# Start-up loads, first-head projection and score placement in the retention layer

A Trainium2 kernel in Tile, reviewed for correctness before it was run.

## The reference

~~~python
import jax
import jax.numpy as jnp
from jax import lax
import numpy as np
D_MODEL = 2048
BATCH = 1
SEQ = 256
DEPTH = 2
N_A_LAYERS = DEPTH // 2
N_B_LAYERS = DEPTH - N_A_LAYERS
RMS_EPS = 1e-6
RET_HEADS = 8
RET_QK_DIM = D_MODEL // RET_HEADS
RET_V_DIM = 2 * RET_QK_DIM
RET_CHUNK = 128
ROPE_BASE = 10000.0
RET_PROJ = 2 * RET_HEADS * RET_QK_DIM + 2 * RET_HEADS * RET_V_DIM
NSA_Q_HEADS = 16
NSA_KV_HEADS = 4
NSA_GROUP = NSA_Q_HEADS // NSA_KV_HEADS
NSA_HEAD_DIM = 128
N_BRANCH = 3
CMP_BLOCK = 32
CMP_STRIDE = 16
CMP_HIDDEN = 256
SLC_BLOCK = 64
SLC_TOPK = 16
WIN = 512
NSA_Q_BLOCK = 64
CMP_RATIO = CMP_BLOCK // CMP_STRIDE
SLC_RATIO = SLC_BLOCK // CMP_STRIDE
NSA_Q_PROJ = NSA_Q_HEADS * NSA_HEAD_DIM + N_BRANCH * NSA_Q_HEADS
NSA_KV_PROJ = 2 * N_BRANCH * NSA_KV_HEADS * NSA_HEAD_DIM
NEG = -1e30
SEL_FORCE = 1e30
D_FF = 4096
CONV_W = 3
kernel_name = "retention_nsa_yoco_convffn"
def rmsnorm(x, gain):
    xf = x.astype(jnp.float32)
    y = xf * lax.rsqrt(jnp.mean(xf * xf, axis=-1, keepdims=True) + RMS_EPS)
    return (y * gain.astype(jnp.float32)).astype(x.dtype)
def rotary(x, pos):
    half = x.shape[-1] // 2
    freqs = ROPE_BASE ** (-jnp.arange(half, dtype=jnp.float32) / half)
    ang = pos[:, None] * freqs[None, :]
    cos = jnp.cos(ang)[None, :, None, :]
    sin = jnp.sin(ang)[None, :, None, :]
    x1 = x[..., :half].astype(jnp.float32)
    x2 = x[..., half:].astype(jnp.float32)
    return jnp.concatenate([x1 * cos - x2 * sin, x1 * sin + x2 * cos], axis=-1).astype(x.dtype)
def retention(xn, w_in, gn_gain, w_out):
    B, S, _ = xn.shape
    H, dk, dv, C = RET_HEADS, RET_QK_DIM, RET_V_DIM, RET_CHUNK
    nC = S // C
    proj = xn @ w_in
    q, k, v, g = jnp.split(proj, [H * dk, 2 * H * dk, 2 * H * dk + H * dv], axis=-1)
    pos = jnp.arange(S, dtype=jnp.float32)
    q = rotary(q.reshape(B, S, H, dk), pos)
    k = rotary(k.reshape(B, S, H, dk), pos) * (dk ** -0.5)
    v = v.reshape(B, S, H, dv)
    def chunks(t):
        return t.reshape(B, nC, C, H, t.shape[-1]).transpose(0, 3, 1, 2, 4)
    qc, kc, vc = chunks(q), chunks(k), chunks(v)
    log_gamma = jnp.log(1.0 - 2.0 ** (-5.0 - jnp.arange(H, dtype=jnp.float32)))
    idx = jnp.arange(C, dtype=jnp.float32)
    diff = idx[:, None] - idx[None, :]
    decay_in = jnp.where(diff >= 0, jnp.exp(jnp.maximum(diff, 0.0)[None] * log_gamma[:, None, None]), 0.0)
    scores = jnp.einsum('bhnqd,bhnkd->bhnqk', qc, kc) * decay_in[None, :, None]
    inner = jnp.einsum('bhnqk,bhnke->bhnqe', scores, vc)
    q_decay = jnp.exp((idx[None, :] + 1.0) * log_gamma[:, None])
    k_decay = jnp.exp((C - 1.0 - idx[None, :]) * log_gamma[:, None])
    chunk_decay = jnp.exp(C * log_gamma)
    def step(state, inp):
        q_i, k_i, v_i = inp
        cross = jnp.einsum('bhqd,bhde->bhqe', q_i, state) * q_decay[None, :, :, None]
        state = state * chunk_decay[None, :, None, None] + jnp.einsum(
            'bhkd,bhke->bhde', k_i * k_decay[None, :, :, None], v_i)
        return state, cross
    state0 = jnp.zeros((B, H, dk, dv), jnp.float32)
    xs = (qc.transpose(2, 0, 1, 3, 4), kc.transpose(2, 0, 1, 3, 4), vc.transpose(2, 0, 1, 3, 4))
    _, cross = lax.scan(step, state0, xs)
    out = inner + cross.transpose(1, 2, 0, 3, 4)
    out = out.transpose(0, 2, 3, 1, 4).reshape(B, S, H, dv).astype(jnp.float32)
    mu = jnp.mean(out, axis=-1, keepdims=True)
    var = jnp.mean(jnp.square(out - mu), axis=-1, keepdims=True)
    out = ((out - mu) * lax.rsqrt(var + RMS_EPS)).reshape(B, S, H * dv) * gn_gain.astype(jnp.float32)
    y = jax.nn.silu(g.astype(jnp.float32)) * out
    return y.astype(xn.dtype) @ w_out
def conv_ffn(xn, w_in, conv_w, conv_b, w_out):
    S = xn.shape[1]
    u = xn @ w_in
    up = jnp.pad(u, ((0, 0), (CONV_W - 1, 0), (0, 0)))
    c = conv_b
    for tap in range(CONV_W):
        c = c + up[:, tap:tap + S] * conv_w[tap]
    a, b = jnp.split(c, 2, axis=-1)
    return (jax.nn.silu(a) * b) @ w_out
def compress_blocks(t, pe, w1, w2):
    B, S, H, d = t.shape
    n = S // CMP_STRIDE
    n_cmp = n - CMP_RATIO + 1
    ch = t.reshape(B, n, CMP_STRIDE, H, d)
    blocks = jnp.concatenate([ch[:, r:r + n_cmp] for r in range(CMP_RATIO)], axis=2)
    blocks = blocks + pe[None, None, :, None, :]
    blocks = blocks.transpose(0, 1, 3, 2, 4).reshape(B, n_cmp, H, CMP_BLOCK * d)
    return jax.nn.gelu(blocks @ w1) @ w2
def nsa_shared_kv(hn, w_kv, cmp_pe_k, cmp_w1_k, cmp_w2_k, cmp_pe_v, cmp_w1_v, cmp_w2_v):
    B, S, _ = hn.shape
    kv = (hn @ w_kv).reshape(B, S, 2 * N_BRANCH, NSA_KV_HEADS, NSA_HEAD_DIM)
    k_cmp = compress_blocks(kv[:, :, 0], cmp_pe_k, cmp_w1_k, cmp_w2_k)
    v_cmp = compress_blocks(kv[:, :, 1], cmp_pe_v, cmp_w1_v, cmp_w2_v)
    return (k_cmp, v_cmp, kv[:, :, 2], kv[:, :, 3], kv[:, :, 4], kv[:, :, 5])
def nsa_attention(xn, w_q, w_o, k_cmp, v_cmp, k_slc, v_slc, k_win, v_win):
    B, S, _ = xn.shape
    Hkv, G, d, Qb = NSA_KV_HEADS, NSA_GROUP, NSA_HEAD_DIM, NSA_Q_BLOCK
    proj = xn @ w_q
    q = proj[..., :NSA_Q_HEADS * d].reshape(B, S, Hkv, G, d) * (d ** -0.5)
    gates = jax.nn.sigmoid(proj[..., NSA_Q_HEADS * d:].astype(jnp.float32)).reshape(B, S, Hkv, G, N_BRANCH)
    n_cmp = k_cmp.shape[1]
    n_sel = S // SLC_BLOCK
    top_k = min(SLC_TOPK, n_sel)
    cmp_end = jnp.arange(n_cmp) * CMP_STRIDE + CMP_BLOCK - 1
    ks_blk = k_slc.reshape(B, n_sel, SLC_BLOCK, Hkv, d).transpose(0, 3, 1, 2, 4)
    vs_blk = v_slc.reshape(B, n_sel, SLC_BLOCK, Hkv, d).transpose(0, 3, 1, 2, 4)
    kw_pad = jnp.pad(k_win, ((0, 0), (WIN, 0), (0, 0), (0, 0)))
    vw_pad = jnp.pad(v_win, ((0, 0), (WIN, 0), (0, 0), (0, 0)))
    bi = jnp.arange(B)[:, None, None, None]
    hi = jnp.arange(Hkv)[None, None, :, None]
    j_sel = jnp.arange(n_sel)
    def block(start):
        qb = lax.dynamic_slice_in_dim(q, start, Qb, axis=1)
        gb = lax.dynamic_slice_in_dim(gates, start, Qb, axis=1)
        t = start + jnp.arange(Qb)
        s = jnp.einsum('bqhgd,bchd->bhgqc', qb, k_cmp).astype(jnp.float32)
        m_cmp = cmp_end[None, :] <= t[:, None]
        p_cmp = jax.nn.softmax(jnp.where(m_cmp, s, NEG), axis=-1) * m_cmp
        o_cmp = jnp.einsum('bhgqc,bchd->bqhgd', p_cmp.astype(v_cmp.dtype), v_cmp)
        imp = p_cmp.sum(axis=2)
        imp = jnp.pad(imp, ((0, 0), (0, 0), (0, 0), (CMP_RATIO - 1, CMP_RATIO - 1)))
        p_slc = imp[..., 0:SLC_RATIO * n_sel:SLC_RATIO]
        for r in range(1, SLC_RATIO + CMP_RATIO - 1):
            p_slc = p_slc + imp[..., r:r + SLC_RATIO * n_sel:SLC_RATIO]
        cur = t // SLC_BLOCK
        forced = (j_sel[None, :] == 0) | (j_sel[None, :] == cur[:, None]) | (j_sel[None, :] == cur[:, None] - 1)
        valid = j_sel[None, :] <= cur[:, None]
        sel_score = jnp.where(forced, SEL_FORCE, jnp.where(valid, p_slc, NEG))
        _, idx = lax.top_k(sel_score.transpose(0, 2, 1, 3), top_k)
        kg = ks_blk[bi, hi, idx].reshape(B, Qb, Hkv, top_k * SLC_BLOCK, d)
        vg = vs_blk[bi, hi, idx].reshape(B, Qb, Hkv, top_k * SLC_BLOCK, d)
        tok = (idx[..., None] * SLC_BLOCK + jnp.arange(SLC_BLOCK)).reshape(B, Qb, Hkv, top_k * SLC_BLOCK)
        m_slc = (tok <= t[None, :, None, None])[:, :, :, None, :]
        s = jnp.einsum('bqhgd,bqhkd->bqhgk', qb, kg).astype(jnp.float32)
        p = jax.nn.softmax(jnp.where(m_slc, s, NEG), axis=-1)
        o_slc = jnp.einsum('bqhgk,bqhkd->bqhgd', p.astype(vg.dtype), vg)
        kw = lax.dynamic_slice_in_dim(kw_pad, start, WIN + Qb, axis=1)
        vw = lax.dynamic_slice_in_dim(vw_pad, start, WIN + Qb, axis=1)
        pos = start - WIN + jnp.arange(WIN + Qb)
        m_win = (pos[None, :] <= t[:, None]) & (pos[None, :] > t[:, None] - WIN) & (pos[None, :] >= 0)
        s = jnp.einsum('bqhgd,bkhd->bhgqk', qb, kw).astype(jnp.float32)
        p = jax.nn.softmax(jnp.where(m_win, s, NEG), axis=-1)
        o_win = jnp.einsum('bhgqk,bkhd->bqhgd', p.astype(vw.dtype), vw)
        o = gb[..., 0:1] * o_cmp + gb[..., 1:2] * o_slc + gb[..., 2:3] * o_win
        return o.astype(xn.dtype)
    starts = jnp.arange(S // Qb) * Qb
    out = lax.map(block, starts)
    out = out.transpose(1, 0, 2, 3, 4, 5).reshape(B, S, NSA_Q_HEADS * d)
    return out @ w_o
def setup_inputs(seed: int = 0) -> dict:
    key = jax.random.key(seed)
    ks = jax.random.split(key, 24)
    f32 = jnp.float32
    d = NSA_HEAD_DIM
    def nrm(k, shape, scale):
        return jax.random.normal(k, shape, f32) * scale
    return {
        "x": nrm(ks[0], (BATCH, SEQ, D_MODEL), 1.0),
        "norm_mix_gain": 1.0 + nrm(ks[1], (DEPTH, D_MODEL), 0.02),
        "norm_ffn_gain": 1.0 + nrm(ks[2], (DEPTH, D_MODEL), 0.02),
        "ret_w_in": nrm(ks[3], (N_A_LAYERS, D_MODEL, RET_PROJ), D_MODEL ** -0.5),
        "ret_gn_gain": 1.0 + nrm(ks[4], (N_A_LAYERS, RET_HEADS * RET_V_DIM), 0.02),
        "ret_w_out": nrm(ks[5], (N_A_LAYERS, RET_HEADS * RET_V_DIM, D_MODEL), (RET_HEADS * RET_V_DIM) ** -0.5),
        "nsa_kv_norm_gain": 1.0 + nrm(ks[6], (D_MODEL,), 0.02),
        "nsa_w_kv": nrm(ks[7], (D_MODEL, NSA_KV_PROJ), D_MODEL ** -0.5),
        "cmp_pe_k": nrm(ks[8], (CMP_BLOCK, d), 0.1),
        "cmp_w1_k": nrm(ks[9], (CMP_BLOCK * d, CMP_HIDDEN), (CMP_BLOCK * d) ** -0.5),
        "cmp_w2_k": nrm(ks[10], (CMP_HIDDEN, d), CMP_HIDDEN ** -0.5),
        "cmp_pe_v": nrm(ks[11], (CMP_BLOCK, d), 0.1),
        "cmp_w1_v": nrm(ks[12], (CMP_BLOCK * d, CMP_HIDDEN), (CMP_BLOCK * d) ** -0.5),
        "cmp_w2_v": nrm(ks[13], (CMP_HIDDEN, d), CMP_HIDDEN ** -0.5),
        "nsa_w_q": nrm(ks[14], (N_B_LAYERS, D_MODEL, NSA_Q_PROJ), D_MODEL ** -0.5),
        "nsa_w_o": nrm(ks[15], (N_B_LAYERS, NSA_Q_HEADS * d, D_MODEL), (NSA_Q_HEADS * d) ** -0.5),
        "ffn_w_in": nrm(ks[16], (DEPTH, D_MODEL, 2 * D_FF), D_MODEL ** -0.5),
        "ffn_conv_w": nrm(ks[17], (DEPTH, CONV_W, 2 * D_FF), CONV_W ** -0.5),
        "ffn_conv_b": nrm(ks[18], (DEPTH, 2 * D_FF), 0.01),
        "ffn_w_out": nrm(ks[19], (DEPTH, D_FF, D_MODEL), D_FF ** -0.5),
        "final_norm_gain": 1.0 + nrm(ks[20], (D_MODEL,), 0.02),
    }
def reference(x, norm_mix_gain, norm_ffn_gain, ret_w_in, ret_gn_gain, ret_w_out, nsa_kv_norm_gain, nsa_w_kv,
              cmp_pe_k, cmp_w1_k, cmp_w2_k, cmp_pe_v, cmp_w1_v, cmp_w2_v, nsa_w_q, nsa_w_o,
              ffn_w_in, ffn_conv_w, ffn_conv_b, ffn_w_out, final_norm_gain):
    h = x
    shared = None
    for layer in range(DEPTH):
        xn = rmsnorm(h, norm_mix_gain[layer])
        if layer < N_A_LAYERS:
            h = h + retention(xn, ret_w_in[layer], ret_gn_gain[layer], ret_w_out[layer])
        else:
            if layer == N_A_LAYERS:
                shared = nsa_shared_kv(rmsnorm(h, nsa_kv_norm_gain), nsa_w_kv, cmp_pe_k, cmp_w1_k, cmp_w2_k,
                                       cmp_pe_v, cmp_w1_v, cmp_w2_v)
            b = layer - N_A_LAYERS
            h = h + nsa_attention(xn, nsa_w_q[b], nsa_w_o[b], *shared)
        h = h + conv_ffn(rmsnorm(h, norm_ffn_gain[layer]), ffn_w_in[layer], ffn_conv_w[layer],
                         ffn_conv_b[layer], ffn_w_out[layer])
    return rmsnorm(h, final_norm_gain)
_drawn_inputs = setup_inputs
def setup_inputs(seed=0):
    import zlib
    import numpy as np
    out = dict(_drawn_inputs(seed))
    spreads = {}
    factors = {'norm_ffn_gain': 3.004,
     'ret_gn_gain': 4.51,
     'nsa_kv_norm_gain': 8.0,
     'cmp_pe_k': 8.0,
     'ffn_conv_b': 6.211,
     'final_norm_gain': 8.21,
     'cmp_pe_v': 8.0}
    for name, (base, spread) in spreads.items():
        noise = np.random.default_rng([zlib.crc32(name.encode()), seed]).standard_normal(out[name].shape)
        drawn = base * np.exp(spread * noise) if base else spread * noise
        out[name] = jnp.asarray(drawn.astype(out[name].dtype))
    for name, factor in factors.items():
        out[name] = (out[name] * factor).astype(out[name].dtype)
    return out
~~~

## The kernel before

This version passed the check below.

Parts that the change does not touch are left out, as marked.

~~~python
from collections import deque
from contextlib import ExitStack
import numpy as np
import concourse.bass as bass
import concourse.tile as tile
from concourse import mybir
from concourse._compat import with_exitstack
F32 = mybir.dt.float32
F32R = mybir.dt.float32r
AF = mybir.ActivationFunctionType
ALU = mybir.AluOpType
AX = mybir.AxisListType
PSUM = bass.MemoryType.PSUM
P = 128
S = 256
D = 2048
KT = D // P
EPS = 1e-6
RH = 8
QH = 16
HKV = 4
NC_CMP = 15
DFF = 4096
NEG = -1e30
RAW = 3
HALVES = 3
AHEAD = 2
CA = {}
CB = {}
# ... lines 30 to 35 left out
NA = _columns(CA, [("mix0", 16), ("ident", 128)])
NB = _columns(CB, [
# ... lines 38 to 41 left out
CM = {}
NM = _columns(CM, [("pek", 32), ("pev", 32), ("w2k", 256), ("w2v", 256)])
def chunk_order():
# ... lines 45 to 47 left out
    for h in range(RH):
        for j in range(4 if h == 0 else 0, 12):
            yield from both("wA", h, j)
    for m, k in [(0, 0), (1, 0), (0, 1), (1, 1)] + [(m, k) for m in range(2, KT) for k in range(2)]:
        yield from both("wO", m, k)
    for l in range(2):
        if l == 1:
            w1 = [(("w1", b, ch), half) for b in range(2) for ch in range(4) for half in range(2)]
            for n, (b, h) in enumerate((b, h) for b in (0, 2, 1, 3) for h in range(HKV)):
                yield ("wKV", b * 4 + h), 0
# ... lines 58 to 65 left out
            for h in range(QH):
                yield from both("wQ", h)
            for m in range(KT):
                yield from both("wo", m)
        for j in range(DFF // P):
            for ab in range(2):
                yield from both(f"wF{l}", j, ab)
        for m in range(KT):
            for k in range(2):
                yield from both(f"wG{l}", m, k)
@with_exitstack
def decoder(ctx: ExitStack, tc: tile.TileContext, i, out, upto=99, dbg=None):
    nc = tc.nc
    V, A, G, T = nc.vector, nc.scalar, nc.gpsimd, nc.tensor
    cpool = ctx.enter_context(tc.tile_pool(name="cpool", bufs=1))
    wpool = ctx.enter_context(tc.tile_pool(name="wpool", bufs=1))
    apool = ctx.enter_context(tc.tile_pool(name="apool", bufs=1))
    tpool = ctx.enter_context(tc.tile_pool(name="tpool", bufs=1))
    psj = ctx.enter_context(tc.tile_pool(name="psj", bufs=4, space=PSUM))
    psa = ctx.enter_context(tc.tile_pool(name="psa", bufs=4, space=PSUM))
    ca = cpool.tile([P, NA], F32, name="ca")
    cb = cpool.tile([P, NB], F32, name="cb")
    tables = [(ca, CA), (cb, CB)]
    def c(name, lo=0, n=None):
        t, tab = next(x for x in tables if name in x[1])
        a, b = tab[name]
        return t[:, a + lo:(b if n is None else a + lo + n)]
    nc.sync.dma_start(ca[:, :16], i["ca"][:, :16])
    ident = c("ident")
    ones = cpool.tile([P, 1], F32, name="ones")
    V.memset(ones, 1.0)
    mhalf = cpool.tile([P, 2], F32, name="mhalf")
    A.activation(mhalf, ones.to_broadcast([P, 2]), AF.Copy, scale=-0.5)
    def psum_j(name):
        return psj.tile([P, 512], F32, tag="pj", name=name)
    def psum_a(name):
        return psa.tile([P, 512], F32, tag="pa", name=name)
    def split(src, name, n=1024):
        hi = wpool.tile([P, 1024], F32R, tag="wh", bufs=HALVES, name=f"h_{name}")
        lo = wpool.tile([P, 1024], F32R, tag="wl", bufs=HALVES, name=f"l_{name}")
        A.activation(hi[:, :n], src, AF.Copy)
        V.tensor_tensor(lo[:, :n], src, hi[:, :n].bitcast(F32), op=ALU.subtract)
        return hi, lo
    plan = chunk_order()
    held, loaded, ready = {}, deque(), deque()
    def load_ahead():
        while len({key for key, _ in loaded}) < RAW:
            unit = next(plan, None)
            if unit is None:
                return
            key = unit[0]
            if unit[1] == 0:
                src = i[key[0]]
                for k in key[1:]:
                    src = src[k]
                held[key] = wpool.tile([P, 2048], F32, tag="raw", bufs=RAW,
                                       name="r_" + "_".join(str(k) for k in key))[:, :src.shape[-1]]
                nc.sync.dma_start(held[key], src)
            loaded.append(unit)
    def split_ahead(n):
# ... lines 126 to 132 left out
    def weights(*key):
        for half in range(1 if key[0] == "wGate" else 2):
            split_ahead(AHEAD)
            unit, parts_ = ready.popleft()
            assert unit == (key, half)
            yield parts_
    def act(name):
        return apool.tile([P, KT, 2, S], F32R, tag="act", bufs=3, name=name)
    def tmp(name, shape=(P, S), bufs=3):
        return tpool.tile(list(shape), F32, tag=f"t{name}", bufs=bufs, name=name)
    def halves(pool, src, tag, name, bufs):
        n = src.shape[-1]
        hi = pool.tile([P, n], F32R, tag=f"{tag}h", bufs=bufs, name=f"{name}_h")
        lo = pool.tile([P, n], F32R, tag=f"{tag}l", bufs=bufs, name=f"{name}_l")
        A.activation(hi, src, AF.Copy)
        V.tensor_tensor(lo, src, hi.bitcast(F32), op=ALU.subtract)
        return hi, lo
    def mm3(ps, a, b, start, stop):
        T.matmul(ps, a[0], b[0], start=start, stop=False)
        T.matmul(ps, a[1], b[0], start=False, stop=False)
        T.matmul(ps, a[0], b[1], start=False, stop=stop)
    def feat_high(ps, hi, ws, x, first):
        T.matmul(ps, hi[:, ws], x.rearrange("p a t -> p (a t)"), start=first, stop=False)
    def feat_low(ps, lo, ws, x, last):
        T.matmul(ps[:, S:], lo[:, ws], x[:, 0], start=False, stop=last)
    def feat(ps, hi, lo, xs, k0, n, between=None):
        ws = [slice(kk * P, (kk + 1) * P) for kk in range(8)]
        for kk in range(8):
            if between and k0 + kk in between[0]:
                between[1]()
            feat_high(ps, hi, ws[kk], xs[kk], k0 + kk == 0)
        for kk in range(8):
            feat_low(ps, lo, ws[kk], xs[kk], k0 + kk == n - 1)
    def proj_feat(xs, keys, name, between=None):
        ps = psum_j(f"pf_{name}")
        n = 16 * len(keys)
        k = 0
        for key in keys:
            for hi, lo in weights(*key):
                feat(ps, hi, lo, [xs[i // 16][:, i % 16] for i in range(k, k + 8)], k, n, between)
                k += 8
        return ps
    def proj_tok(xs, keys, name, between=None):
        ps = [psum_j(f"pt_{name}_{t}") for t in range(2)]
        k = 0
        for key in keys:
            for hi, lo in weights(*key):
                for kk in range(2):
                    if between and k in between[0]:
                        between[1]()
                    ws = slice(kk * 512, (kk + 1) * 512)
                    for t in range(2):
                        ts = slice(t * P, (t + 1) * P)
                        T.matmul(ps[t], xs[:, k, 0, ts], hi[:, ws], start=k == 0, stop=False)
                        T.matmul(ps[t], xs[:, k, 0, ts], lo[:, ws], start=False, stop=False)
                        T.matmul(ps[t], xs[:, k, 1, ts], hi[:, ws], start=False, stop=k == KT - 1)
                    k += 1
        return ps
    def merge(dst, ps, name):
        low = tmp("low", bufs=2)
        low = low[:ps.shape[0]]
        A.activation(low, ps[:, S:], AF.Copy)
        V.tensor_tensor(dst, ps[:, :S], low, op=ALU.add)
    def parts(xs, k, src, gain):
        A.activation(xs[:, k, 0], src, AF.Copy, scale=gain)
        V.scalar_tensor_tensor(xs[:, k, 1], src, gain, xs[:, k, 0].bitcast(F32),
                               op0=ALU.mult, op1=ALU.subtract)
    def norm_scales(ssum, name, done):
        ps = psum_a(f"ns_{name}")
        for t in range(2):
            for k, part in enumerate(ssum):
                T.matmul(ps[:, t:t + 1], part[:, t * P:(t + 1) * P], ones,
                         start=k == 0, stop=k == len(ssum) - 1)
        ms = tmp("ms", (P, 2), 2)
        V.tensor_scalar(ms, ps[:, :2], 1.0 / D, EPS, op0=ALU.mult, op1=ALU.add)
        col = cpool.tile([P, 2], F32, tag="rcol", bufs=2, name=f"rcol_{name}")
        G.tensor_tensor(col, ms, mhalf, op=ALU.pow)
        yield
        pr = psum_a(f"nr_{name}")
        for t in range(2):
            T.transpose(pr[:, t * P:(t + 1) * P], col[:, t:t + 1].to_broadcast([P, P]), ident)
        row = cpool.tile([P, S], F32, tag="rrow", bufs=2, name=f"rrow_{name}")
        A.activation(row, pr[:, :S], AF.Copy)
        done(col, row)
        yield
    xs = act("xs_ret")
    with tc.tile_pool(name="rpool", bufs=1) as rp:
        xr = act("xraw").rearrange("p k a t -> p (k a) t").bitcast(F32)
        first = [psum_j("pA0_0"), psum_j("pA0_1"), psum_a("pA0_2"), psum_a("pA0_3")]
        ssum = rp.tile([P, S], F32, name="ssum")
        rope = rp.tile([P, 2, S], F32, name="rope")
        raw = None
        for k0, k1 in ((0, 1), (1, 2), (2, 4), (4, 6), (6, 8), (8, 10), (10, 12), (12, 14), (14, 16)):
            if k0 % 4 == 0:
                raw = wpool.tile([P, 2048], F32, tag="raw", bufs=RAW, name=f"r_first{k0}")
            n = (k1 - k0) * P
            piece = raw[:, (k0 % 4) * 512:(k0 % 4) * 512 + 4 * n]
            nc.sync.dma_start(xr[:, k0:k1], i["xT"][:, k0:k1])
            nc.sync.dma_start(piece.rearrange("p (m c) -> p m c", m=4),
                              i["wA"][0, 0:4, :, k0 * P:k1 * P].rearrange("m p c -> p m c"))
            if k0 == 4:
                nc.sync.dma_start(ca[:, 16:], i["ca"][:, 16:])
                nc.sync.dma_start(rope, i["rope"])
            for k in range(k0, k1):
                parts(xs, k, xr[:, k], c("mix0", k, 1))
            hi, lo = split(piece, f"first{k0}", 4 * n)
            for m in range(4):
                for k in range(k0, k1):
                    feat_high(first[m], hi, slice(m * n + (k - k0) * P, m * n + (k - k0 + 1) * P), xs[:, k], k == 0)
            for m in range(4):
                for k in range(k0, k1):
                    feat_low(first[m], lo, slice(m * n + (k - k0) * P, m * n + (k - k0 + 1) * P), xs[:, k],
                             k == KT - 1)
        for k in range(KT):
            if k == 0:
                G.tensor_tensor(ssum, xr[:, k], xr[:, k], op=ALU.mult)
            else:
                sq = tmp("sq", bufs=2)
                G.tensor_tensor(sq, xr[:, k], xr[:, k], op=ALU.mult)
                G.tensor_tensor(ssum, ssum, sq, op=ALU.add)
        scales = []
        def scaled(col, row):
            scales.extend((col, row))
            for t in range(2):
                G.tensor_tensor(rope[:, t], rope[:, t], row, op=ALU.mult)
        norm = norm_scales((ssum,), "ret", scaled).__next__
        cosr, sinr = rope[:, 0:1], rope[:, 1:2]
        ys = [act("ys0"), act("ys1")]
        late = []
        def heads_end():
            for f in late:
                f()
            late.clear()
        for h in range(RH):
            raws = []
            for w in range(2):
                raw = rp.tile([P, 2, S], F32, tag="raw", bufs=2, name=f"raw{h}_{w}")
                for m in range(2):
                    ps = (first[2 * w + m] if h == 0 else
                          proj_feat([xs], [("wA", h, 2 * w + m)], f"A{h}_{w}_{m}"))
                    merge(raw[:, m], ps, "qk")
                    if m == 1:
                        heads_end()
                raws.append(raw)
            pv = proj_tok(xs, [("wA", h, 4 + ch) for ch in range(4)], f"v{h}", ((8, 13), norm) if h == 0 else None)
            dec = rp.tile([P, 384], F32, tag="dec", bufs=2, name=f"dec{h}")
            nc.sync.dma_start(dec, i["decay"][h])
            if h == 0:
                nc.sync.dma_start(cb, i["cb"])
            rcol = scales[0]
            rot = []
            for w, raw in enumerate(raws):
                t1 = rp.tile([P, 2, S], F32, tag="t1", name=f"t1_{h}_{w}")
                t2 = rp.tile([P, 2, S], F32, tag="t2", name=f"t2_{h}_{w}")
                G.tensor_tensor(t1, raw, cosr.to_broadcast([P, 2, S]), op=ALU.mult)
                V.tensor_tensor(t2, raw, sinr.to_broadcast([P, 2, S]), op=ALU.mult)
                ro = rp.tile([P, 2, S], F32, tag=f"rot{w}", name=f"rot{h}_{w}")
                V.tensor_tensor(ro[:, 0], t1[:, 0], t2[:, 1], op=ALU.subtract)
                V.tensor_tensor(ro[:, 1], t2[:, 0], t1[:, 1], op=ALU.add)
                rot.append(ro)
            qr, kr = rot
            v = []
            for t in range(2):
                vt = rp.tile([P, 512], F32, tag=f"t{1 + t}", name=f"v{h}_{t}")
                V.tensor_scalar(vt, pv[t], rcol[:, t:t + 1], None, op0=ALU.mult)
                v.append(halves(rp, vt, "v", f"v{h}_{t}", 2))
            pss = psum_a(f"sc{h}")
            for d in range(2):
                T.matmul(pss[:, 0:S], kr[:, d, 0:P], qr[:, d, :], start=d == 0, stop=d == 1)
            for d in range(2):
                T.matmul(pss[:, S:S + P], kr[:, d, P:S], qr[:, d, P:S], start=d == 0, stop=d == 1)
            sc = rp.tile([P, 384], F32, tag="sc", name=f"sc{h}")
            V.tensor_tensor(sc, pss[:, :384], dec, op=ALU.mult)
            sc = halves(rp, sc, "sc", f"sc{h}", 1)
            pg = proj_tok(xs, [("wA", h, 8 + ch) for ch in range(4)], f"g{h}")
            gt = []
            for t in range(2):
                g = rp.tile([P, 512], F32, tag="g", bufs=2, name=f"g{h}_{t}")
                A.activation(g, pg[t], AF.Silu, scale=rcol[:, t:t + 1])
                gt.append(g)
            y = []
            for t in range(2):
                po = psum_a(f"po{h}_{t}")
                mm3(po, [sc[a][:, t * P:(t + 1) * P] for a in range(2)], v[0], True, t == 0)
                if t == 1:
                    mm3(po, [sc[a][:, S:] for a in range(2)], v[1], False, True)
                st = tmp("st", (P, 6), 2)
                V.bn_stats(st, po)
                mv = tmp("mv", (P, 2), 2)
                V.bn_aggr(mv, st)
                ve = tmp("ve", (P, 1), 2)
                V.tensor_scalar(ve, mv[:, 1:2], EPS, None, op0=ALU.add)
                rs = tmp("rs", (P, 1), 2)
                G.tensor_tensor(rs, ve, mhalf[:, :1], op=ALU.pow)
                yt = rp.tile([P, 512], F32, tag="y", bufs=2, name=f"y{h}_{t}")
                V.tensor_scalar(yt, po, mv[:, 0:1], rs, op0=ALU.subtract, op1=ALU.mult)
                G.tensor_tensor(yt, gt[t], yt, op=ALU.mult)
                y.append(yt)
            def finish(h=h, y=y):
                for e2 in range(2):
                    pt = psum_a(f"yt{h}_{e2}")
                    for e in range(2):
                        for t in range(2):
# ... lines 336 to 342 left out
        for k in range(2):
            if k == 1:
                heads_end()
            for m in range(2):
                for half, (hi, lo) in enumerate(weights("wO", m, k)):
                    feat(first_out[m], hi, lo, [ys[k][:, half * 8 + kk] for kk in range(8)], k * 16 + half * 8, 32)
    hpool = ctx.enter_context(tc.tile_pool(name="hpool", bufs=1))
    hT = hpool.tile([P, KT, S], F32, name="hT")
    for hf in range(2):
        nc.sync.dma_start(hT[:, hf * 8:(hf + 1) * 8], i["xT"][:, hf * 8:(hf + 1) * 8])
    def finish(m):
        A.activation(hT[:, m], hT[:, m], AF.Copy, scale=c("fin", m, 1))
    def residual(xk, wsrc, nxt, name, first=()):
        ssum = hpool.tile([P, S], F32, tag="ssum", bufs=1, name=f"ssum_{name}")
        for m in range(KT):
            ps = first[m] if m < len(first) else proj_feat(xk, wsrc(m), f"{name}_{m}")
            low = tmp("low", bufs=2)
            A.activation(low, ps[:, S:], AF.Copy)
            if nxt is None and m == KT - 1:
                V.tensor_tensor(hT[:, m], ps[:, :S], hT[:, m], op=ALU.add)
                V.tensor_tensor(hT[:, m], hT[:, m], low, op=ALU.add)
# ... lines 364 to 369 left out
            V.tensor_tensor(hT[:, m], ps[:, :S], lr, op=ALU.add)
            if nxt is not None:
                parts(nxt[0], m, hT[:, m], c(nxt[1], m, 1))
            if m == 0:
                G.tensor_tensor(ssum, hT[:, m], hT[:, m], op=ALU.mult)
            else:
                sq = tmp("sq", bufs=2)
                G.tensor_tensor(sq, hT[:, m], hT[:, m], op=ALU.mult)
                G.tensor_tensor(ssum, ssum, sq, op=ALU.add)
            if nxt is None:
                finish(m)
        return (ssum,)
    def ffn(l, xf, ssum, fp):
        scales = []
        norm = norm_scales(ssum, f"f{l}", lambda col, row: scales.append(row)).__next__
        hid = [act(f"hid{l}_0"), act(f"hid{l}_1")]
        cw, cbias = f"cw{l}", f"cb{l}"
        def proj(j, ab):
            return proj_feat([xf], [(f"wF{l}", j, ab)], f"F{l}_{j}_{ab}", ((2, 8), norm) if j == 0 and ab else None)
        for j in range(DFF // P):
            cc = []
            pair = [proj(j, ab) for ab in range(2)] if j == 0 else None
            for ab in range(2):
                m = ab * 32 + j
                ps = pair[ab] if pair else proj(j, ab)
                rrow = scales[0]
                u0 = fp.tile([P, S], F32, tag="u0", bufs=3, name=f"u0_{l}_{j}_{ab}")
                merge(u0, ps, "u")
                u = fp.tile([P, S], F32, tag="u", bufs=3, name=f"u_{l}_{j}_{ab}")
                G.tensor_tensor(u, u0, rrow, op=ALU.mult)
                ct = fp.tile([P, S], F32, tag="c", bufs=4, name=f"c_{l}_{j}_{ab}")
                A.activation(ct, u, AF.Identity, bias=c(cbias, m, 1), scale=c(cw, 3 * m + 2, 1))
                V.scalar_tensor_tensor(ct[:, 1:], u[:, :S - 1], c(cw, 3 * m + 1, 1), ct[:, 1:],
                                       op0=ALU.mult, op1=ALU.add)
# ... lines 404 to 406 left out
            sa = fp.tile([P, S], F32, tag="sa", bufs=2, name=f"sa_{l}_{j}")
            A.activation(sa, cc[0], AF.Silu)
            hd = fp.tile([P, S], F32, tag="hd", bufs=2, name=f"hd_{l}_{j}")
            V.tensor_tensor(hd, sa, cc[1], op=ALU.mult)
            x = hid[j // 16][:, j % 16]
            A.activation(x[:, 0], hd, AF.Copy)
            V.tensor_tensor(x[:, 1], hd, x[:, 0].bitcast(F32), op=ALU.subtract)
        return hid
    xf = act("xs_f0")
    ssum = residual(ys, lambda m: [("wO", m, k) for k in range(2)], (xf, "ffn0"), "O", first_out)
    if upto == 1:
        nc.sync.dma_start(out, hT)
        return
    with tc.tile_pool(name="fpool0", bufs=1) as fp:
# ... lines 421 to 423 left out
    if upto == 2:
        nc.sync.dma_start(out, hT)
        return
    with tc.tile_pool(name="kpool", bufs=1) as kp:
# ... lines 428 to 430 left out
        vlast = kp.tile([P, 512], F32R, name="vlast")
        vall = [[room[:, 4352 + 512 * k:4864 + 512 * k] if k < 7 else vlast for k in range(4 * a, 4 * a + 4)]
                for a in range(2)]
        kc = kp.tile([P, HKV, 16], F32, name="kc")
        G.memset(kc, 0.0)
        vc = kp.tile([96, HKV, P], F32R, name="vc")
        rq = kp.tile([P, S], F32, name="rq")
        scales = []
        def scaled(col, row):
            scales.extend((col, row))
            A.activation(rq, row, AF.Copy, scale=float(P) ** -0.5)
        norm = norm_scales(ssum, "kv", scaled).__next__
        with tc.tile_pool(name="bpool", bufs=1) as bp:
            cm = bp.tile([P, NM], F32, name="cm")
            nc.sync.dma_start(cm, i["cm"])
            tables.append((cm, CM))
            kvc = [bp.tile([P, HKV, S], F32, name=f"kvc{b}") for b in range(2)]
            xq = act("xs_q")
            def blocks(b, ch):
                r0 = ch * 8
                pe = c("pek" if b == 0 else "pev")
                blk = bp.tile([P, HKV, NC_CMP, 8], F32, tag="blk", bufs=1, name=f"blk{b}_{ch}")
                kv = kvc[b]
                for h in range(HKV):
                    win = bass.AP(tensor=kv.tensor, offset=kv[:, h, r0:r0 + 1].offset,
                                  ap=[list(kv.ap[0]), [16, NC_CMP], [1, 8]])
                    G.tensor_tensor(blk[:, h], win,
                                    pe[:, r0:r0 + 8].unsqueeze(1).to_broadcast([P, NC_CMP, 8]),
                                    op=ALU.add)
                yield
                bs = bp.tile([P, 8, 120], F32R, tag="bs", bufs=2, name=f"bs{b}_{ch}")
                view = blk.rearrange("p h n r -> p r (h n)")
                A.activation(bs[:, :, :60], view, AF.Copy)
                V.tensor_tensor(bs[:, :, 60:], view, bs[:, :, :60].bitcast(F32), op=ALU.subtract)
                yield bs
            def block_mlp(b):
                ph = psum_a(f"ph{b}")
                blks = [blocks(b, ch) for ch in range(4)]
                next(blks[0])
                yield
                bs = next(blks[0])
                yield
                for ch in range(4):
                    for half, parts_ in enumerate(weights("w1", b, ch)):
# ... lines 475 to 484 left out
                        elif half == 1:
                            hs = bp.tile([120, 256], F32, tag="hs", name=f"hs{b}")
# ... lines 487 to 492 left out
                hx = bp.tile([P, 2, 60], F32, tag="hx", name=f"hx{b}")
                A.activation(hx, ptv[:, :, 60:120], AF.Copy)
                V.tensor_tensor(hx, ptv[:, :, :60], hx, op=ALU.add)
                x2 = bp.tile([P, 2, 60], F32, tag="x2", name=f"x2{b}")
# ... lines 497 to 503 left out
                if b == 1:
                    hg = bp.tile([P, 2, HKV, 96], F32, tag="hg", name="hg")
# ... lines 506 to 519 left out
                else:
# ... lines 521 to 524 left out
                    high = bp.tile([96, 512], F32R, tag="vt", name="high")
# ... lines 526 to 569 left out
            for b in range(2):
                pv = proj_tok(xkv, [("wKVt", b * 4 + ch) for ch in range(4)], f"V{b}",
                              ((3, 7, 11, 15) if b == 0 else (3, 7, 15), mlp1))
                for t in range(2):
                    vt = bp.tile([P, 512], F32, tag="vt", name=f"vt{b}_{t}")
# ... lines 575 to 579 left out
        with tc.tile_pool(name="npool", bufs=1) as np_:
            pg = psum_j("pgate")
            (gh, gl), = weights("wGate")
            for k in range(KT):
                ws = slice(k * 48, (k + 1) * 48)
                T.matmul(pg[:48], gh[:, ws], xq[:, k].rearrange("p a t -> p (a t)"),
                         start=k == 0, stop=False)
                T.matmul(pg[:48, S:], gl[:, ws], xq[:, k, 0], start=False, stop=k == KT - 1)
            graw = tmp("lowr")
            merge(graw[:48], pg[:48], "gate")
            pgt = psum_a("pgt")
            for t in range(2):
                T.transpose(pgt[:, t * 48:(t + 1) * 48], graw[:48, t * P:(t + 1) * P], ident[:48, :48])
            rh = tmp("rh", (P, 2), 1)
            V.tensor_scalar(rh, rcol, 0.5, None, op0=ALU.mult)
            gates = np_.tile([P, 2, 48], F32, name="gates")
            for t in range(2):
                A.activation(gates[:, t], pgt[:, t * 48:(t + 1) * 48], AF.Tanh, scale=rh[:, t:t + 1])
            V.tensor_scalar(gates, gates, 1.0, 0.5, op0=ALU.add, op1=ALU.mult)
            causal = c("causal").unsqueeze(1).to_broadcast([P, 2, P])
            cadd = c("cadd").rearrange("p (t n) -> p t n", t=2)
            cmul = c("cmul").rearrange("p (t n) -> p t n", t=2)
            st = [{} for _ in range(QH)]
            pair = {}
            pc3 = [np_.tile([P, 2, 96], F32, name=f"pc3_{k}") for k in range(2)]
            for t in pc3:
                G.memset(t, 0.0)
            def query(hq):
                d = st[hq]
                ps = psum_j(f"pf_Q{hq}")
                for half, (hi, lo) in enumerate(weights("wQ", hq)):
                    if half:
                        yield
                    feat(ps, hi, lo, [xq[:, half * 8 + kk] for kk in range(8)], half * 8, KT)
                u0 = tmp("lowr")
                merge(u0, ps, "q")
                d["q"] = np_.tile([P, S], F32, tag="qT", bufs=2, name=f"qT{hq}")
                G.tensor_tensor(d["q"], u0, rq, op=ALU.mult)
                d["qs"] = halves(np_, d["q"], "qs", f"qs{hq}", 2)
                yield
            def scores(hq):
                d, hk = st[hq], hq // 4
                sums = np_.tile([P, 2, 3], F32, tag="sums", bufs=2, name=f"sums{hq}")
                nmx = np_.tile([P, 2, 3], F32, tag="nmx", bufs=2, name=f"nmx{hq}")
                s0 = psum_a(f"s0_{hq}")
                mm3(s0[:, :272], [q[:, :P] for q in d["qs"]], [k[:, hk, 0] for k in kall], True, True)
                T.matmul(s0[:, 272:287], d["q"][:, P:], kc[:, hk, :15], start=True, stop=True)
                s1 = psum_a(f"s1_{hq}")
                mm3(s1, [q[:, P:] for q in d["qs"]], [k[:, hk, :, :S] for k in kall], True, True)
                v0 = s0[:, :S].rearrange("p (b k) -> p b k", b=2)
# ... lines 630 to 637 left out
                p0 = np_.tile([P, 2, P], F32, tag="p0", bufs=2, name=f"p0_{hq}")
                p1 = np_.tile([P, 2, S], F32, tag="p1", bufs=2, name=f"p1_{hq}")
                pc = np_.tile([P, 2, 15], F32, tag="pc", bufs=2, name=f"pc_{hq}")
# ... lines 641 to 648 left out
                al = np_.tile([P, 2, 3], F32, tag="al", bufs=2, name=f"al{hq}")
# ... lines 650 to 656 left out
                high = p3[:, :, 0::2, :15].bitcast(F32R)
                A.activation(high, pc.to_broadcast([P, 2, 2, 15]), AF.Copy)
                for b in range(2):
                    V.tensor_scalar(p0[:, b], p0[:, b], al[:, 0, 1 + b:2 + b], None, op0=ALU.mult)
                    V.tensor_scalar(p1[:, b], p1[:, b], al[:, 1, 1 + b:2 + b], None, op0=ALU.mult)
                V.tensor_tensor(p3[:, :, 1:2, :15], pc, p3[:, :, 0:1, :15], op=ALU.subtract)
                d["p"] = p0, p1, pc3[hq % 2]
            def turn(hq):
                p0, p1, pc = st[hq]["p"]
                e = hq % 2
                if not e:
                    pair["cT"] = np_.tile([96, 2, S], F32R, tag="cT", name=f"cT{hq}")
                    pair["pT"] = [[np_.tile([P, 2, 384], F32R, tag=f"pT{b}{a}", name=f"pT{hq}_{b}{a}")
                                   for a in range(2)] for b in range(2)]
                for b in range(2):
                    pt = psum_a(f"pt{hq}_{b}")
                    T.transpose(pt[:, 0:P], p0[:, b], ident)
                    T.transpose(pt[:, P:S], p1[:, b, :P], ident)
                    T.transpose(pt[:, S:384], p1[:, b, P:], ident)
                    T.transpose(pt[:96, 384:512], pc[:, b], ident)
                    hi, lo = pair["pT"][b]
                    A.activation(hi[:, e], pt[:, :384], AF.Copy)
                    V.tensor_tensor(lo[:, e], pt[:, :384], hi[:, e].bitcast(F32), op=ALU.subtract)
                    A.activation(pair["cT"][:, e, b * P:(b + 1) * P], pt[:96, 384:512], AF.Copy)
            def values(hq):
                hk = hq // 4
                hs = slice(hk * P, (hk + 1) * P)
                po = psum_j(f"o{hq}").rearrange("p (e t) -> p e t", e=2)
                for b in range(2):
# ... lines 686 to 690 left out
                o = oT[:, hq - 1:hq + 1]
                A.activation(o[:, :, 0], po, AF.Copy)
                V.tensor_tensor(o[:, :, 1], po, o[:, :, 0].bitcast(F32), op=ALU.subtract)
            def output():
                ps = [psum_j(f"pf_W_{m}") for m in range(2)]
                late = []
                for m in range(2):
                    for half, (hi, lo) in enumerate(weights("wo", m)):
                        ready_ = [kk for kk in range(8) if half * 8 + kk < QH - 4 + 2 * m]
                        for kk in range(8):
                            k, ws = half * 8 + kk, slice(kk * P, (kk + 1) * P)
                            high = feat_high, (ps[m], hi, ws, oT[:, k], k == 0)
                            low = feat_low, (ps[m], lo, ws, oT[:, k], k == KT - 1)
                            if kk in ready_:
                                high[0](*high[1])
                            else:
                                late += high, low
                        for kk in ready_:
                            feat_low(ps[m], lo, slice(kk * P, (kk + 1) * P), oT[:, half * 8 + kk], False)
                        yield
                for f, args in late:
# ... lines 712 to 729 left out
    if upto == 3:
        nc.sync.dma_start(out, hT)
        return
    with tc.tile_pool(name="fpool1", bufs=1) as fp:
        hid = ffn(1, xf, ssum, fp)
        ssum = residual(hid, lambda m: [("wG1", m, k) for k in range(2)], None, "G1")
        scales = []
        list(norm_scales(ssum, "fin", lambda col, row: scales.append(row)))
        scale = scales[0].unsqueeze(1)
        for eng, a, b in ((V, 0, 1), (G, 14, 16), (V, 1, 2), (V, 2, 4), (V, 4, 6), (G, 12, 14), (V, 6, 8), (V, 8, 10), (V, 10, 12)):
            eng.tensor_tensor(hT[:, a:b], hT[:, a:b], scale.to_broadcast([P, b - a, S]), op=ALU.mult)
            nc.sync.dma_start(out[:, a:b], hT[:, a:b])
def _feat(w):
    k, m = w.shape
    return w.reshape(k // P, P, m // P, P).transpose(2, 1, 0, 3)
def _vec(v):
    return v.reshape(-1, P).T
def layouts(inp):
    g = {k: np.asarray(v) for k, v in inp.items()}
    a = {}
    a["xT"] = g["x"][0].T.reshape(KT, P, S).transpose(1, 0, 2)
    w = g["ret_w_in"][0]
    qk = w[:, :4096].reshape(KT, P, 2, RH, 2, P).transpose(3, 2, 4, 1, 0, 5).reshape(RH, 4, P, 2048)
    vg = w[:, 4096:].reshape(4, 4, P, 2, RH, 512).transpose(4, 3, 0, 2, 1, 5).reshape(RH, 8, P, 2048)
    a["wA"] = np.concatenate([qk, vg], axis=1)
    a["wO"] = g["ret_w_out"][0].reshape(2, KT, P, KT, P).transpose(3, 0, 2, 1, 4).reshape(KT, 2, P, 2048)
    for l in range(2):
        a[f"wF{l}"] = g["ffn_w_in"][l].reshape(KT, P, 2, 32, P).transpose(3, 2, 1, 0, 4).reshape(32, 2, P, 2048)
        a[f"wG{l}"] = g["ffn_w_out"][l].reshape(2, KT, P, KT, P).transpose(3, 0, 2, 1, 4).reshape(KT, 2, P, 2048)
    w = g["nsa_w_kv"]
    a["wKV"] = w.reshape(KT, P, 6, HKV, P).transpose(2, 3, 1, 0, 4)[[0, 1, 2, 4]].reshape(16, P, 2048)
    a["wKVt"] = w.reshape(4, 4, P, 6, 512).transpose(3, 0, 2, 1, 4)[[3, 5]].reshape(8, P, 2048)
    a["w1"] = np.stack([g[n].reshape(4, 8, P, 256).transpose(0, 2, 1, 3).reshape(4, P, 2048)
                        for n in ("cmp_w1_k", "cmp_w1_v")])
    w = g["nsa_w_q"][0]
    a["wQ"] = _feat(w[:, :2048]).reshape(KT, P, 2048)
    a["wGate"] = w[:, 2048:].reshape(KT, P, 48).transpose(1, 0, 2).reshape(P, 768)
    a["wo"] = _feat(g["nsa_w_o"][0]).reshape(KT, P, 2048)
    half = 128
    pos = np.arange(S, dtype=np.float64)
    freq = (np.float32(10000.0) ** (-np.arange(half, dtype=np.float32) / np.float32(half))).astype(np.float32)
    ang = (freq[:, None] * pos[None, :].astype(np.float32)).astype(np.float32).astype(np.float64)
    gam = np.log(1.0 - 2.0 ** (-5.0 - np.arange(RH)))
    kk, qq = np.arange(P)[:, None], np.arange(S)[None, :]
    diff = qq - kk
    dec = np.where(diff >= 0, np.exp(np.maximum(diff, 0)[None] * gam[:, None, None]), 0.0) * 256.0 ** -0.5
    a["decay"] = np.concatenate([dec, dec[:, :, :P]], axis=2)
    tok = np.arange(P)
    causal = np.where(tok[None, :] <= tok[:, None], 0.0, NEG)
    seen = [(np.arange(NC_CMP) * 16 + 31)[None, :] <= (tok + t * P)[:, None] for t in range(2)]
    cmul = np.concatenate(seen, axis=1)
    a["rope"] = np.stack([np.cos(ang), np.sin(ang)], axis=1)
    tab = {
# ... lines 783 to 787 left out
        "pek": g["cmp_pe_k"].T, "pev": g["cmp_pe_v"].T,
        "w2k": g["cmp_w2_k"].reshape(2, P, P).transpose(1, 0, 2).reshape(P, 256),
        "w2v": g["cmp_w2_v"].reshape(2, P, P).transpose(1, 0, 2).reshape(P, 256),
    }
    for l in range(2):
        tab[f"cw{l}"] = g["ffn_conv_w"][l].reshape(3, 64, P).transpose(2, 1, 0).reshape(P, 192)
        tab[f"cb{l}"] = _vec(g["ffn_conv_b"][l])
    for name, cols, n in (("ca", CA, NA), ("cb", CB, NB), ("cm", CM, NM)):
        t = np.zeros((P, n), np.float32)
        for k, (lo, hi) in cols.items():
            t[:, lo:hi] = tab[k]
        a[name] = t
    return {k: np.ascontiguousarray(v, dtype=np.float32) for k, v in a.items()}
def kernel(**inputs):
# ... lines 802 to 805 left out
    aps = {n: nc.dram_tensor(f"in_{n}", a.shape, F32, kind="ExternalInput").ap() for n, a in arrays.items()}
    out = nc.dram_tensor("out_0", (P, KT, S), F32, kind="ExternalOutput").ap()
# ... lines 808 to 810 left out
    got = r.results[0]["out_0"]
    return np.ascontiguousarray(got.transpose(1, 0, 2).reshape(D, S).T.reshape(1, S, D))
~~~

## The change

The change shortens the start of the kernel and removes PE stalls in the retention heads. The first pieces of `x` and the gain columns go out on the Activation queue, and the first head's query and key weights come from a new packed array `wA0` with long contiguous rows. Activation and Vector work of the first projection is pinned to program order, and the less urgent loads and the `mhalf` write move later. The norm steps move later in the first value projection, and each head's score matmuls are issued inside its gate projection so that rotary work can overlap PE work.

~~~diff
--- before.py
+++ after.py
@@ -89,14 +89,12 @@
     def c(name, lo=0, n=None):
         t, tab = next(x for x in tables if name in x[1])
         a, b = tab[name]
         return t[:, a + lo:(b if n is None else a + lo + n)]
-    nc.sync.dma_start(ca[:, :16], i["ca"][:, :16])
     ident = c("ident")
     ones = cpool.tile([P, 1], F32, name="ones")
     V.memset(ones, 1.0)
     mhalf = cpool.tile([P, 2], F32, name="mhalf")
-    A.activation(mhalf, ones.to_broadcast([P, 2]), AF.Copy, scale=-0.5)
     def psum_j(name):
         return psj.tile([P, 512], F32, tag="pj", name=name)
     def psum_a(name):
         return psa.tile([P, 512], F32, tag="pa", name=name)
@@ -221,31 +219,38 @@
         first = [psum_j("pA0_0"), psum_j("pA0_1"), psum_a("pA0_2"), psum_a("pA0_3")]
         ssum = rp.tile([P, S], F32, name="ssum")
         rope = rp.tile([P, 2, S], F32, name="rope")
         raw = None
+        order = ctx.enter_context(ExitStack())
+        order.enter_context(tc.manual_schedule(engines={mybir.EngineType.Activation, mybir.EngineType.DVE}))
+        A.dma_start(xr[:, 0:1], i["xT"][:, 0:1])
+        A.dma_start(ca[:, :16], i["ca"][:, :16])
+        A.dma_start(xr[:, 1:2], i["xT"][:, 1:2])
         for k0, k1 in ((0, 1), (1, 2), (2, 4), (4, 6), (6, 8), (8, 10), (10, 12), (12, 14), (14, 16)):
             if k0 % 4 == 0:
                 raw = wpool.tile([P, 2048], F32, tag="raw", bufs=RAW, name=f"r_first{k0}")
             n = (k1 - k0) * P
             piece = raw[:, (k0 % 4) * 512:(k0 % 4) * 512 + 4 * n]
-            nc.sync.dma_start(xr[:, k0:k1], i["xT"][:, k0:k1])
-            nc.sync.dma_start(piece.rearrange("p (m c) -> p m c", m=4),
-                              i["wA"][0, 0:4, :, k0 * P:k1 * P].rearrange("m p c -> p m c"))
-            if k0 == 4:
+            if k0 >= 2:
+                nc.sync.dma_start(xr[:, k0:k1], i["xT"][:, k0:k1])
+            nc.sync.dma_start(piece, i["wA0"][:, k0 * 512:k1 * 512])
+            if k0 == 14:
                 nc.sync.dma_start(ca[:, 16:], i["ca"][:, 16:])
                 nc.sync.dma_start(rope, i["rope"])
             for k in range(k0, k1):
                 parts(xs, k, xr[:, k], c("mix0", k, 1))
             hi, lo = split(piece, f"first{k0}", 4 * n)
             for m in range(4):
                 for k in range(k0, k1):
-                    feat_high(first[m], hi, slice(m * n + (k - k0) * P, m * n + (k - k0 + 1) * P), xs[:, k], k == 0)
+                    feat_high(first[m], hi, slice((k - k0) * 512 + m * P, (k - k0) * 512 + (m + 1) * P), xs[:, k], k == 0)
             for m in range(4):
                 for k in range(k0, k1):
-                    feat_low(first[m], lo, slice(m * n + (k - k0) * P, m * n + (k - k0 + 1) * P), xs[:, k],
+                    feat_low(first[m], lo, slice((k - k0) * 512 + m * P, (k - k0) * 512 + (m + 1) * P), xs[:, k],
                              k == KT - 1)
-        for k in range(KT):
-            if k == 0:
+        A.activation(mhalf, ones.to_broadcast([P, 2]), AF.Copy, scale=-0.5)
+        order.close()
+        for k in list(range(8, KT)) + list(range(8)):
+            if k == 8:
                 G.tensor_tensor(ssum, xr[:, k], xr[:, k], op=ALU.mult)
             else:
                 sq = tmp("sq", bufs=2)
                 G.tensor_tensor(sq, xr[:, k], xr[:, k], op=ALU.mult)
@@ -273,9 +278,9 @@
                     merge(raw[:, m], ps, "qk")
                     if m == 1:
                         heads_end()
                 raws.append(raw)
-            pv = proj_tok(xs, [("wA", h, 4 + ch) for ch in range(4)], f"v{h}", ((8, 13), norm) if h == 0 else None)
+            pv = proj_tok(xs, [("wA", h, 4 + ch) for ch in range(4)], f"v{h}", ((12, 15), norm) if h == 0 else None)
             dec = rp.tile([P, 384], F32, tag="dec", bufs=2, name=f"dec{h}")
             nc.sync.dma_start(dec, i["decay"][h])
             if h == 0:
                 nc.sync.dma_start(cb, i["cb"])
@@ -295,17 +300,19 @@
             for t in range(2):
                 vt = rp.tile([P, 512], F32, tag=f"t{1 + t}", name=f"v{h}_{t}")
                 V.tensor_scalar(vt, pv[t], rcol[:, t:t + 1], None, op0=ALU.mult)
                 v.append(halves(rp, vt, "v", f"v{h}_{t}", 2))
-            pss = psum_a(f"sc{h}")
-            for d in range(2):
-                T.matmul(pss[:, 0:S], kr[:, d, 0:P], qr[:, d, :], start=d == 0, stop=d == 1)
-            for d in range(2):
-                T.matmul(pss[:, S:S + P], kr[:, d, P:S], qr[:, d, P:S], start=d == 0, stop=d == 1)
-            sc = rp.tile([P, 384], F32, tag="sc", name=f"sc{h}")
-            V.tensor_tensor(sc, pss[:, :384], dec, op=ALU.mult)
-            sc = halves(rp, sc, "sc", f"sc{h}", 1)
-            pg = proj_tok(xs, [("wA", h, 8 + ch) for ch in range(4)], f"g{h}")
+            sc = []
+            def score():
+                pss = psum_a(f"sc{h}")
+                for d in range(2):
+                    T.matmul(pss[:, 0:S], kr[:, d, 0:P], qr[:, d, :], start=d == 0, stop=d == 1)
+                for d in range(2):
+                    T.matmul(pss[:, S:S + P], kr[:, d, P:S], qr[:, d, P:S], start=d == 0, stop=d == 1)
+                raw_ = rp.tile([P, 384], F32, tag="sc", name=f"sc{h}")
+                V.tensor_tensor(raw_, pss[:, :384], dec, op=ALU.mult)
+                sc.extend(halves(rp, raw_, "sc", f"sc{h}", 1))
+            pg = proj_tok(xs, [("wA", h, 8 + ch) for ch in range(4)], f"g{h}", ((6,), score))
             gt = []
             for t in range(2):
                 g = rp.tile([P, 512], F32, tag="g", bufs=2, name=f"g{h}_{t}")
                 A.activation(g, pg[t], AF.Silu, scale=rcol[:, t:t + 1])
@@ -751,8 +758,9 @@
     w = g["ret_w_in"][0]
     qk = w[:, :4096].reshape(KT, P, 2, RH, 2, P).transpose(3, 2, 4, 1, 0, 5).reshape(RH, 4, P, 2048)
     vg = w[:, 4096:].reshape(4, 4, P, 2, RH, 512).transpose(4, 3, 0, 2, 1, 5).reshape(RH, 8, P, 2048)
     a["wA"] = np.concatenate([qk, vg], axis=1)
+    a["wA0"] = qk[0].reshape(4, P, KT, P).transpose(1, 2, 0, 3).reshape(P, KT * 512)
     a["wO"] = g["ret_w_out"][0].reshape(2, KT, P, KT, P).transpose(3, 0, 2, 1, 4).reshape(KT, 2, P, 2048)
     for l in range(2):
         a[f"wF{l}"] = g["ffn_w_in"][l].reshape(KT, P, 2, 32, P).transpose(3, 2, 1, 0, 4).reshape(32, 2, P, 2048)
         a[f"wG{l}"] = g["ffn_w_out"][l].reshape(2, KT, P, KT, P).transpose(3, 0, 2, 1, 4).reshape(KT, 2, P, 2048)
~~~

## The check

The check is the build for the chip, then a run in the instruction-level simulator with its race detector on. The run must end, and the outputs must be finite and agree with the reference within bounds. The ways it can end:

A. it passes
B. a data race: two accesses to the same memory (SBUF, PSUM or DRAM) that nothing orders, a PSUM bank conflict among them
C. a semaphore race: a wait that different increments can meet, or an increment or clear that is not ordered with a wait and can change what the wait sees
D. deadlock or hang: instructions wait on each other for ever, whether the build finds the cycle, the simulator stops, or the run times out
E. NaN or inf turns up in an output or on the way
F. wrong values: finite, but they differ from the reference by more than the check allows
G. a read of memory that was never written or still holds another tile's data, or an access out of bounds
H. the build refuses the kernel: no space, an operand or instruction that the hardware rules do not allow, or a check of the builder such as low-precision accumulation
I. the chip stops the program with an error

## The review, before the run

**Packed layout (silent wrong values if off).** `qk[0]` is (4, P, 2048). `.reshape(4, P, KT, P).transpose(1, 2, 0, 3)` gives p, k, m, c, so block (k, m) starts at column `k*512 + m*128`. The load reads `i["wA0"][:, k0 * 512:k1 * 512]` into `piece`, whose width is `4*n = (k1-k0)*512`. After `split`, both `feat_high` and `feat_low` slice at `(k - k0) * 512 + m * P`. For k0=14, k=15, m=3 that is 896:1024, inside the 1024-wide half. Within `raw`, `(k0 % 4) * 512` gives 0, 512, 1024, and then 0 and 1024 for each later tile, so no piece overlaps or overflows 2048. `wA0` is a key of `layouts`, and the DRAM tensors are created from the arrays.

**Loads.** x columns 0 and 1 are written by `A.dma_start`. The `if k0 >= 2` guard leaves columns 2 to 15 to `nc.sync`, so each column is written exactly once. `ca[:, :16]` is issued before the first `parts` reads `c("mix0", k, 1)`. `ca[:, 16:]` and `rope` arrive at k0=14. Their readers, the `ident` transposes and the scaling in `scaled`, come later in program order. Tile orders DMA against readers across queues.

**Pinned order on Activation and Vector.** This is where a build deadlock could hide.
- `wh` and `wl` have three slots. The fourth `split` waits for the first iteration's matmuls, which need only x column 0 and the first `hi`/`lo`; both come earlier in the pinned order.
- `raw` has three slots and four `r_first` tiles. `r_first12` waits for the splits of `r_first0`, which are the first three iterations.
- PE and SP are not pinned, and nothing they do here waits for a later pinned instruction.
- `mhalf` is written last in the region and reads `ones`, whose memset precedes the region. Its first reader is the `pow` in `norm_scales`, later in program order.
- `order.close()` ends the region, and the outer exit then finds an empty stack.

**Sum of squares.** The order is 8..15 then 0..7, and `if k == 8` matches the first trip, so `ssum` is initialised before any add. All 16 terms enter once. Only fp32 rounding order changes.

**Norm generator.** `(12, 15)` lies within k = 0..15, so `norm` runs exactly twice and `scales` is filled before `rcol = scales[0]`. The transposes on PE also precede the first rotary products that use `rope`.

**Deferred scores.** `score` runs once per head, at k=6 of the gate projection, in the same loop iteration. The closure therefore sees this head's `kr`, `qr`, `dec` and `h`. `sc` holds two entries before `sc[a][:, ...]` is read by `mm3`. The local name `raw_` avoids shadowing `raw`.

**PSUM.** The gate sums use `pj` banks and `pss` uses a `pa` bank, so `start=True` in `score` clears no bits of the open gate groups; the Trainium skill's PSUM page limits that clearing to the bank written. The order of `pa` allocations per head is unchanged: previous `yt` pair, then `sc`, then two `po`. In head 0, `ns` and `nr` come after `first[2]` and `first[3]`, whose merges precede them. `pj` holds two value and two gate banks, and nothing freeing a value bank waits for the gate projection's end.

**Reuse.** `rot0`, `rot1` and `dec` are read later than before. The next head's rotary writes wait for that read. The `dec` load two heads on waits for a score whose weights were loaded earlier on the SP queue. No cycle follows. The `sc`, `sch` and `scl` slots are released by the previous head's `po` matmuls.

**SBUF and dtypes.** No tile was added or enlarged, and the F32R producers are the same.

**Least trust:** `tc.manual_schedule(...)` around mixed DMA and compute on Activation. A refusal or a slot deadlock there would show at build time, but the dependency trace shows no cycle.

A 0.90, B 0.01, C 0.01, D 0.03, E 0.005, F 0.015, G 0.01, H 0.015, I 0.005

Forecast: A.

## The result

The version passed the check. It also gave the right result on a Trainium2 chip.

## Which parts matter

Each of these was run through the same check:

- the change without its part at lines 93 to 93 (from `nc.sync.dma_start(ca[:, :16], i["ca"][:, :16])`) of the kernel before: passed the check

## Why

The version passed the simulator check and gave the right result on a Trainium2 chip. The places that could have broken it hold for these reasons.

**Packed weights.** `a["wA0"]` puts block (k, m) at column `k*512 + m*128`. The load takes `k0 * 512:k1 * 512`, and both matmul loops slice at `(k - k0) * 512 + m * P`. In the pieces of one k (k0 = 0 and 1) n is 128, so the old formula `m * n + (k - k0) * P` gives the same columns. In the other seven pieces n is 256 and the formulas part. For k − k0 = 1 and m = 0, the old one gives 128 and the new one 512. Keeping the old formula in the `feat_high` loop would have paired weights with the wrong features and given finite wrong values (not run).

**Loads split over two queues.** `A.dma_start` writes columns 0 and 1 of `xr`, and `if k0 >= 2` leaves the rest to `nc.sync`. Every column is written once, before its `parts` call in code order. The ordering against readers is Tile's, since the code has no explicit semaphore. The run without the part at line 93 keeps the early `nc.sync` load of `ca[:, :16]`, so those columns are written twice with the same bytes. It passed, so removing that load is not needed for correctness.

**Pinned Activation and Vector order.** Each `split` writes a `wh` and a `wl` tile, three slots each. From the fourth trip on, the waiter is that trip's `split`, and the holder is the matmuls of three trips earlier. Those need `parts` and `split` of their own and earlier trips, which stand earlier in the pinned order. `r_first12` is the fourth raw tile in three slots. It waits for the splits of `r_first0`, made in the first three trips. `mhalf` is written last in the region, and its first reader, the `pow` in `norm_scales`, comes later. A use of `mhalf` placed inside the region before that write would have read unwritten memory or been refused (not run).

**Sum of squares.** The loop starts at 8 and tests `if k == 8`, so the first trip writes `ssum`. With the old test `k == 0`, the first add would have read it unwritten, and the trip k = 0 would have overwritten the eight terms before it (not run).

**Norm and scores.** `norm` must run twice before `rcol = scales[0]`. `(12, 15)` lies inside the 16 values of k, so it does. `score` reads `h`, `kr`, `qr` and `dec` as free names. It runs at k = 6 of the same head's gate projection, so it sees that head's values and fills `sc` before `mm3` uses it. Called after the loop had rebound those names, it would have needed bound defaults as `finish(h=h, y=y)` has.

**PSUM.** The open gate sums lie in `psj` banks and the scores in a `psa` bank, so `start=True` in `score` cannot reset a gate sum. The order of `psa` tiles is the same as before.

The runs do not separate these places: only the line 93 part was left out. What `tc.manual_schedule` does inside is not shown. Its acceptance rests on the passing build.

## On a chip

The chip run gave the right result, so the simulator pass leaves little open about the values of this version; the line 93 variant is only shown through the check. DMAs issued from SP and Activation share the same 16 engines and nothing in the queues orders their completion, as the Trainium skill's page "DMA: Bandwidth & Descriptors" states, so the order rests on the semaphores Tile emits. Whether the start became faster is shown by nothing above.

## The review in hindsight

The forecast was right. The deciding steps were the layout arithmetic ("block (k, m) starts at column `k*512 + m*128`", checked against load and slices), and the slot trace showing that the matmuls a pinned `split` waits for are fed by earlier pinned work.

One sentence is inexact: "The `sc`, `sch` and `scl` slots are released by the previous head's `po` matmuls." The `sc` tile is `raw_`, which is read only by the two instructions in `halves`, so the previous head's `halves` call releases it. Only `sch` and `scl` wait for the `po` matmuls. The conclusion stands, since both come before the next head's `score`.

The review treated `tc.manual_schedule` as the least trusted place and could only close it by dependency order. The build accepted it.

## What to carry to other kernels

When a packed weight layout changes, derive the column of one block from the host-side transpose and check it against the load and every slice that reads it, using a piece with more than one block along each packed axis (here more than one k), because a piece of one k can hide the error. When work is pinned to program order, check for each slot ring that the release of the tile being replaced does not wait for pinned work that stands later. When a step is moved into a callback, check that it runs the needed number of times before its result is read, and that its free names still hold the values of the right trip.
